# A change to a kernel

A Trainium2 kernel in raw Bass. Each change is traced through the code before it is run; then its result is given, and at the end why.

## The inputs

From the reference program:

~~~python
D_MODEL = 1024
BATCH = 1
SEQ = 256
DEPTH = 2
HEAD_DIM = 64
NSA_HEADS = 8
NSA_GROUPS = 2
NSA_HPG = NSA_HEADS // NSA_GROUPS
CMP_LEN = 32
CMP_STRIDE = 16
CMP_HIDDEN = 256
SEL_BLK = 64
N_SEL = 16
WINDOW = 512
DSA_HEADS = 8
DSA_KV_RANK = 128
IDX_HEADS = 8
IDX_DIM = 64
DSA_TOPK = 256
DIFF_HEADS = 8
DIFF_DIM = 64
D_FF = 4 * D_MODEL
NUM_BUCKETS = 32
MAX_DISTANCE = 128
REL_HEADS = NSA_HEADS + DSA_HEADS
QBLK = 128
N_EVEN = (DEPTH + 1) // 2
N_ODD = DEPTH // 2
ALPHA = (2 * DEPTH) ** 0.25
BETA = (8 * DEPTH) ** -0.25
NEG_INF = -1e30
BIG = 1e9
EPS = 1e-5
NSA_Q = NSA_HEADS * HEAD_DIM
NSA_KV = 2 * NSA_GROUPS * HEAD_DIM
NSA_GATE = NSA_HEADS * 3
DSA_Q = DSA_HEADS * HEAD_DIM
EVEN_SIZES = (NSA_Q, NSA_KV, NSA_KV, NSA_KV, NSA_GATE, DSA_Q, DSA_KV_RANK, IDX_HEADS * IDX_DIM, IDX_DIM, IDX_HEADS)
EVEN_IN = sum(EVEN_SIZES)
EVEN_OUT = NSA_Q + DSA_HEADS * HEAD_DIM
ODD_IN = 3 * DIFF_HEADS * 2 * DIFF_DIM
ODD_OUT = DIFF_HEADS * 2 * DIFF_DIM
DEPTH_2 = 1
CONV_W = 5
def setup_inputs(seed=0):
    out = dict(first_inputs(seed))
    for name, value in second_inputs(seed + 1).items():
        if name != "x":
            out[name + "_2"] = value
    return out
def setup_inputs(seed=0):
    import zlib
    import numpy as np
    out = dict(_drawn_inputs(seed))
    spreads = {}
    factors = {'nsa_pe_k': 19.988,
     'dsa_kv_norm': 8.0,
     'diff_subln': 8.0,
     'dn_out_norm_2': 11.687,
     'q_norm_2': 27.356,
     'k_norm_2': 27.284,
     'norm_mix_post_2': 3.6,
     'norm_mlp_pre_2': 13.642,
     'norm_mlp_post_2': 51.804}
    for name, (base, spread) in spreads.items():
        noise = np.random.default_rng([zlib.crc32(name.encode()), seed]).standard_normal(out[name].shape)
        drawn = base * np.exp(spread * noise) if base else spread * noise
        out[name] = __import__('jax').numpy.asarray(drawn.astype(out[name].dtype))
    for name, factor in factors.items():
        out[name] = (out[name] * factor).astype(out[name].dtype)
    return out
~~~

## The kernel

This version passes the check below. Parts that the changes do not touch are left out, as marked.

~~~python
import math
from contextlib import ExitStack
from functools import partial
import numpy as np
import concourse.bass as bass
from concourse import mybir
F32 = mybir.dt.float32
F32R = mybir.dt.float32r
ALU = mybir.AluOpType
ACT = mybir.ActivationFunctionType
AX_X = mybir.AxisListType.X
ROOTS = "natural_log_exp_and_others"
P = 128
D = 1024
KT = D // P
# ... lines 16 to 31 left out
HALF = 64
# ... lines 33 to 36 left out
CW = SLOT // KT
# ... lines 38 to 57 left out
    at = np.where(dist >= 0, t5_bucket(dist), NUM_BUCKETS)
    return np.ascontiguousarray(rows[at].transpose(0, 2, 1))
def square_masks():
# ... lines 61 to 63 left out
    j = i // HALF * HALF + np.arange(HALF)[None, :]
# ... lines 65 to 79 left out
COLUMNS = (("ident", P), ("c", KT), ("ada_b", 96), ("ln_g", 4 * KT), ("ln_b", 4 * KT), ("mix_pre", KT),
           ("mlp_pre", KT), ("subln", 1), ("dn_norm", 1), ("pe_k", 16), ("pe_v", 16), ("conv", 60))
COL_AT = {}
for _name, _n in COLUMNS:
    COL_AT[_name] = (sum(n for _, n in COLUMNS[:len(COL_AT)]), _n)
N_COLS = sum(n for _, n in COLUMNS)
# ... lines 86 to 92 left out
class Signal:
# ... lines 94 to 99 left out
    def stage(self, name):
        if name not in self.sems:
            self.sems[name] = self.ctx.enter_context(self.nc.semaphore(f"{self.engine}_{name}"))
# ... lines 103 to 113 left out
    def at(self, *name):
        return self.told.get(name, (None, 1)) if self.counting else self.told[name]
# ... lines 116 to 127 left out
    def at(self, name, times=1):
        return self.sems.get(name), 16 * times
# ... lines 130 to 136 left out
    def take(self, e, name, signal, *told, hold=False):
        i = self.free.pop(0)
        if self.emptied[i] is not None:
            of, what = self.emptied[i]
            e.wait_ge(*of.at(*what))
        self.emptied[i] = (signal, told)
        self.by_name[name] = i
        if not hold:
            self.free.append(i)
        return self.t[i]
# ... lines 147 to 158 left out
        self.at, self.top = 0, 0
    def take(self, name, *shape, rows=P, dtype=F32, at=None):
        n = int(np.prod(shape))
        if at is None:
            at, self.at = self.at, self.at + -(-n // 8) * 8
        assert self.base + 4 * (at + n) <= self.end, (name, at, n, (self.end - self.base) // 4)
        self.top = max(self.top, at + n)
        t = self.nc.alloc_sbuf_tensor_at(name, [P, n], dtype, offset=self.base + 4 * at)
        a = t[0:rows, :]
        if len(shape) == 2:
            return a.rearrange("p (a b) -> p a b", a=shape[0])
        if len(shape) == 3:
            return a.rearrange("p (a b c) -> p a b c", a=shape[0], b=shape[1])
        return a
# ... lines 173 to 181 left out
    for step in range(N_UP + LAG):
# ... lines 183 to 200 left out
WIDTH = {"nsa_w2_k": HALF, "nsa_w2_v": HALF, "nsa_w1_k": 256, "nsa_w1_v": 256}
def piece_shape(piece):
    name, _, kind, *at_n = piece
    return (P, KT, sum(at_n[1::2])) if kind == "cols" else (P, at_n[1], WIDTH.get(name, D))
def raw_name(key):
    return "raw_" + (key if isinstance(key, str) else "_".join(str(k) for k in key))
# ... lines 207 to 213 left out
        at, n = at_n
        w = w[:, at * n:at * n + n, :]
    return np.ascontiguousarray(w).reshape(P, -1)
def program(nc, I, out):
    ctx = ExitStack()
    with ctx:
        mem = Memory(nc)
        pe, act, vec, pool = (Signal(nc, ctx, n) for n in ("tensor", "scalar", "vector", "gpsimd"))
        landed = Landed(nc, ctx)
        ps = Banks(nc, ctx)
# ... lines 224 to 228 left out
        c_act = mem.take("c_act", KT)
        c_exp = mem.take("c_exp", KT)
# ... lines 231 to 236 left out
        n_hl = KT * L2 + KT * SEQ
# ... lines 238 to 253 left out
        hH, hL = x_split = halves(0, KT, SEQ)
        oH, oL = halves(KT * L2, KT, SEQ)
        uH, uL = oH, oL
        spare_at = mem.at
        n_tok = mem.take("n_tok", QT, D)
        y_tmp = mem.take("y_tmp", QT, D)
        hT = mem.take("hT", KT, SEQ)
# ... lines 261 to 264 left out
        ada_cols = mem.take("ada_cols", 4, KT)
        mod_cols = mem.take("mod_cols", 2, KT)
# ... lines 267 to 275 left out
        raw = mem.take("raw", 4, SEQ)
# ... lines 277 to 283 left out
        ckvT = mem.take("ckvT", SEQ)
        iw = mem.take("iw", QT, 8)
        kvn_row = mem.take("kvn_row", P, at=relu_at + 864)
        top8 = mem.take("top8", QT, 8)
        gel = mem.take("gel", 2, 2, 30)
        kcT = mem.take("kcT", 2, NCMP)
        v_cmp = mem.take("v_cmp", 2, HALF)
        pc = mem.take("pc", QT * 8, 32)
        w_uv = mem.take("w_uv", 512)
        pcT = mem.take("pcT", 2, SEQ)
        ukT = mem.take("ukT", 4, P)
        NB = 4
        zb = mem.take("zb", NB, UC, at=spare_at)
        pT = mem.take("pT", NB, UC, at=spare_at + NB * UC)
        sq = mem.take("sq", QT, P, at=spare_at + 2 * NB * UC)
        bc = mem.take("bc", QT * 8, NCMP, at=spare_at + 2 * NB * UC + 256)
        blk = mem.take("blk", 2, 16, 32, at=spare_at)
# ... lines 301 to 308 stand in the diff
        relu = mem.take("relu", 2, UC, at=ln_at + 2 * UC)
        olat = mem.take("olat", 2, SEQ, at=ln_at + 4 * UC)
        cst = mem.take("cst", 4, QT * 8, at=relu_at)
        ust = mem.take("ust", NB, 8, at=relu_at + 64)
        dbias = mem.take("dbias", 2, UC, at=relu_at + 96)
        highs.append(mem.take("high2", SLOT, dtype=F32R, at=phase_base + 4640))
        lows.append(mem.take("low2", SLOT, dtype=F32R, at=phase_base + 4640 + SLOT))
        late_at = phase_base + 160
        LATE = 9
        all_masks = mem.take("masks", 6 * P + (2 * JOIN + 1) * HALF, at=late_at)
        masks = all_masks[:, 0:6 * P].rearrange("p (a b) -> p a b", a=6)
        half_masks = all_masks[:, 6 * P:].rearrange("p (a b) -> p a b", a=2 * JOIN + 1)
        after = late_at + (6 + 2 * LEVELS) * P
        a_log_row, dtb_row = mem.take("a_log_row", 8, at=after), mem.take("dtb_row", 8, at=after + 8)
        qk_norm_row = mem.take("qk_norm_row", 2, 64, at=after + 16)
        rope = mem.take("rope", 3, 64, at=after + 144)
        meta_x = mem.take("meta_x", D, rows=META, at=after + 336)
# ... lines 326 to 339 left out
        ada = lambda l, j: [("ada", l, j, 0), ("ada", l, j, 1)]
        raw_ = lambda *name: [("raw", name if len(name) > 1 else name[0])]
# ... lines 342 to 348 left out
        LOADS = [
            *ada(0, 0), *ada(0, 2), *ada(0, 1), *ada(0, 3), *raw_("kv"), *w(0, 1, 2), *ada(0, 4), ("ada", 0, 5, 0),
            *raw_("cmp", 0, 0), *raw_("cmp", 0, 1), *raw_("cmp", 1, 0), ("ada", 0, 5, 1), *raw_("cmp", 1, 1), ("ada", 0, 6, 0),
            *w(3), *raw_("ksv"), *raw_("vwg"), *w(4), ("ada", 0, 6, 1), ("ada", 0, 7, 0), *w(5), ("ada", 0, 7, 1), *w(6),
            ("ada", 0, 8, 0), *w(7), ("ada", 0, 8, 1), *w(8), *ada(0, 9), *w(9, 10, 11),
            *mlp_loads(MLP0, {2 + 2 * i: a for i, a in enumerate(
                [ada(0, 10), ada(0, 11), *[ada(1, j) for j in range(10)]])}),
            *w(*range(OD, MLP1)),
            *mlp_loads(MLP1, {2: ada(1, 10), 4: ada(1, 11)}),
            *w(IN2, IN2 + 1, IN2 + 2), *raw_("ba"), *w(*range(IN2 + 3, OUT2 + 4)), *w(*range(MLP2, MLP2 + 2 * N_UP))]
        o_lands = [mem.take(f"o_land{i}", KT, SEQ, at=split_at[i] + KT * L2) for i in range(2)]
        LANDS = {"o_high": o_lands[0], "o_low": o_lands[1], "x_tok": x_tok, "hT": hT}
        LAND_OF = ("o_high", "o_low", "x_tok", "o_high", "o_low", "x_tok", "o_high", "o_low", "x_tok", "hT")
        BY_SELF = {("ada", 0, 4 + i // 2, i % 2): (name, LAND_OF[:i].count(name) + 1) for i, name in enumerate(LAND_OF)}
        LAND_BEFORE = {item: [o for o in BY_SELF if BY_SELF[o] == (name, nth - 1)] for item, (name, nth) in BY_SELF.items()}
        LOAD_AT = {item: k for k, item in enumerate(LOADS)}
        RING = [item for item in LOADS if item not in BY_SELF]
        RING_AT = {item: k for k, item in enumerate(RING)}
        def item_shape(item):
            if item[0] == "ada":
                return (P, 4, 512)
            return piece_shape(WEIGHTS[item[1]] if item[0] == "w" else RAW[item[1]])
        def source(item):
            if item[0] == "ada":
                return I["ada_halves"][item[1], item[2], item[3]]
            if item[0] == "raw":
                return I[raw_name(item[1])][:, :]
            return I["chunks"][item[1], :, 0:int(np.prod(item_shape(item)[1:]))]
        def in_ring(item):
            if item in BY_SELF:
                t = LANDS[BY_SELF[item][0]].rearrange("p a b -> p (a b)")
                return shaped(t, item_shape(item))
            return shaped(ring[RING_AT[item] % SLOTS], item_shape(item))
        def ring_part(item):
            if item in BY_SELF:
                return in_ring(item).rearrange("p a b -> p (a b)")
            return ring[RING_AT[item] % SLOTS][:, 0:int(np.prod(item_shape(item)[1:]))]
        def ring_landed(item):
            if item in BY_SELF:
                return landed.at("by_" + BY_SELF[item][0], BY_SELF[item][1])
            k = RING_AT[item]
            return landed.at(f"ring{k % SLOTS}", k // SLOTS + 1)
        def low_made(c):
            return vec.at("low", c)
# ... lines 393 to 399 stand in the diff
            e.wait_ge(*ring_landed(("w", c)))
            if BEFORE[c] >= 0:
                e.wait_ge(*pe.at("used", BEFORE[c]))
            e.activation(weights(c)[0], in_ring(("w", c)), ACT.Copy).then_inc(*act.up("high", c))
        def lower_weights(e, c):
            high, low = weights(c)
            e.wait_ge(*act.at("high", c))
            e.tensor_tensor(low, in_ring(("w", c)), high.bitcast(F32), ALU.subtract).then_inc(*vec.up("low", c))
        def split_mm(e, out_, a, b, start, stop):
            (ah, al), (bh, bl) = a, b
            e.matmul(out_, ah, bh, start=start, stop=False)
            e.matmul(out_, ah, bl, start=False, stop=False)
            return e.matmul(out_, al, bh, start=False, stop=stop)
        def feature_product3(e, w, c0, src, toks, out_):
            for k in range(KT):
                last = split_mm(e, out_, (w[0][:, k, c0:c0 + P], w[1][:, k, c0:c0 + P]),
                                (src[0][:, k, toks], src[1][:, k, toks]), k == 0, k == KT - 1)
            return last
        def token_product3(e, w, n_cols, src, toks, out_):
            for k in range(KT):
                last = split_mm(e, out_, (src[0][:, k, toks], src[1][:, k, toks]),
                                (w[0][:, k, 0:n_cols], w[1][:, k, 0:n_cols]), k == 0, k == KT - 1)
# ... lines 422 to 430 left out
                last = e.matmul(out_, src[:, k, toks], w[:, k, c0:c0 + n_cols], start=k == 0, stop=k == n - 1)
            return last
        def rsqrt(e, dst, src, scale, eps, *told):
            n = src.shape[0]
            e.activation(dst, src, ACT.Ln, bias=eps[0:n, 0:1], scale=scale).then_inc(*act.up())
            e.wait_ge(*act.now())
            e.activation(dst, dst, ACT.Exp, scale=-0.5).then_inc(*act.up(*told))
        def keep_running(e, n, *name):
            if n:
                b = ps.take(e, ("idle", *name), pe, "idle", *name)
                for _ in range(n):
                    m = e.matmul(b[:, 0:P], ident, ident, start=True, stop=True)
                m.then_inc(*pe.up("idle", *name))
        def idle_products(e, b, n):
            for _ in range(n):
                e.matmul(b[:, 0:P], ident, ident, start=True, stop=True)
# ... lines 447 to 452 stand in the diff
            for k in range(4):
                m = e.matmul(b[32 * k:32 * k + 32, :], c_wide[:, 4 * kc + k, :], w_[:, k, :], start=kc == 0, stop=kc == 1)
            m.then_inc(*pe.up("ada", 0, j, kc))
        def ada_parts(e, j):
            n = ADA_N[0, j]
            e.wait_ge(*pe.at("ada", 0, j, 1))
            if n >= 2:
                e.wait_ge(*pe.at("ada_sum", n - 2))
            e.activation(ada_acc[:, n % 2, :], ps.of(("parts", j))[:, :], ACT.Copy).then_inc(*act.up("ada", 0, j, 1))
        def ada_op(e, l, j, i):
            n, kc, k = ADA_N[l, j], i // 4, i % 4
            acc, w_ = ada_acc[:, n % 2, :], in_ring(("ada", l, j, kc))
            c_ = c_act[:, i:i + 1]
            if k == 0:
                e.wait_ge(*ring_landed(("ada", l, j, kc)))
            if i == 0:
                e.wait_ge(*pe.at("ada_sum", n - 2))
                e.tensor_scalar(acc, w_[:, k, :], c_, None, ALU.mult).then_inc(*vec.up("ada_op", l, j, i))
            else:
                e.wait_ge(*vec.at("ada_op", l, j, i - 1))
                e.scalar_tensor_tensor(acc, w_[:, k, :], c_, acc, ALU.mult, ALU.add).then_inc(*vec.up("ada_op", l, j, i))
            if k == 3:
                vec.also("ada", l, j, kc)
        def ada_half(e, l, j, kc):
            for k in range(4):
                ada_op(e, l, j, 4 * kc + k)
        def ada_sum(e, l, j):
# ... lines 480 to 486 stand in the diff
                for i in range(4):
                    m = e.matmul(b[:, i:i + 1], acc[:, i * P:(i + 1) * P], ones[:, 0:1], start=True, stop=True)
            m.then_inc(*pe.up("ada_sum", n))
        def ada_put(e, l, j):
            n, part, half = ADA_N[l, j], j // 2, j % 2
            b = ps.of(("ada", n))
            e.wait_ge(*pe.at("ada_sum", n))
            if part in (2, 5):
                rows = gate_rows[:, part // 3, half_cols(half)]
                e.wait_ge(*landed.at(f"gate{part // 3}", l + 1))
                e.scalar_tensor_tensor(rows, b[:, :], 1.0, rows, ALU.add, ALU.add).then_inc(*vec.up("ada_put", n))
            else:
                which = {0: 0, 1: 1, 3: 2, 4: 3}[part]
                e.tensor_tensor(ada_cols[:, which, half * 4:half * 4 + 4], b[:, 0:4], col("ada_b", l * 48 + j * 4, 4),
                                ALU.add).then_inc(*vec.up("ada_put", n))
        def gate_load(e, l, g):
# ... lines 503 to 507 left out
        def modulation(e, sub, ln, *told):
# ... lines 509 to 515 left out
            e.tensor_tensor(mod_cols[:, 1, :], mod_cols[:, 0, :], col("ln_b", ln * KT, KT), ALU.mult).then_inc(*vec.up())
# ... lines 517 to 519 left out
            e.tensor_tensor(mod_cols[:, 0, :], mod_cols[:, 0, :], col("ln_g", ln * KT, KT), ALU.mult).then_inc(*vec.up(*told))
        HALVES = (slice(0, HALF), slice(HALF, P))
# ... lines 522 to 528 left out
        def compress_tensor(e, kv):
            b = ps.take(e, ("hidden", kv), act, "hid_part", kv)
            for lc in range(2):
                w_ = in_ring(("raw", ("cmp", kv, lc)))
                e.wait_ge(*ring_landed(("raw", ("cmp", kv, lc))))
# ... lines 534 to 539 left out
                m.then_inc(*pe.up("raw", ("cmp", kv, lc)))
# ... lines 541 to 549 left out
        def ev_tensor(e):
            e.wait_ge(*landed.at("cols"))
            e.wait_ge(*vec.at("ones"))
            e.wait_ge(*vec.at("c_wide"))
            for n, j in enumerate((0, 2, 1, 3)):
                ps.take(e, ("parts", j), act, "ada", 0, j, 1)
                for kc in range(2):
                    ada_products(e, j, kc)
                keep_running(e, 8 if n < 3 else 3, "parts", j)
                ada_sum(e, 0, j)
# ... lines 560 to 562 left out
            w_ = in_ring(("raw", "kv"))
            e.wait_ge(*ring_landed(("raw", "kv")))
            for i in range(2):
# ... lines 566 to 568 left out
                for t in range(QT):
                    for k in range(4 * i, 4 * i + 4):
                        m = e.matmul(ps.of(("kv", t))[:, 0:P + 8 + HALF], hT[:, k, tok(t)], w_[:, k, :], start=k == 0, stop=k == KT - 1)
            m.then_inc(*pe.up("raw", "kv"))
            for i in range(2):
                e.wait_ge(*vec.at("h", i))
            project(e, 0, "raw")
# ... lines 576 to 583 left out
            for t in range(QT):
                m = e.transpose(b[0:HALF, tok(t)], ik_tok[:, t, :], ident)
            m.then_inc(*pe.up("ik"))
            project(e, 2, "iq1")
            ada_sum(e, 0, 4)
# ... lines 589 to 599 left out
            ada_sum(e, 0, 5)
            w_ = in_ring(("raw", "ksv"))
            b = ps.take(e, "ks", act, "ks")
            e.wait_ge(*ring_landed(("raw", "ksv")))
# ... lines 604 to 607 left out
            m.then_inc(*pe.up("raw", "ksv"))
            project(e, 3, "kw", 1)
            w_ = in_ring(("raw", "vwg"))
            b = ps.take(e, "vwg", act, "gates_in")
            e.wait_ge(*ring_landed(("raw", "vwg")))
            for t in range(QT):
                m = token_product(e, w_, 0, P + 24, hT, tok(t), b[:, t * 160:t * 160 + P + 24])
            m.then_inc(*pe.up("raw", "vwg"))
            project(e, 4, "q0")
            ada_sum(e, 0, 6)
            b = ps.take(e, "kc", act, "kc")
            e.wait_ge(*landed.at("w2", 2))
            e.wait_ge(*vec.at("gelu"))
            for i in range(2):
                m = e.matmul(b[0:HALF, 0:30], w2[:, 0, i, :], gel[:, 0, i, :], start=i == 0, stop=i == 1)
            m.then_inc(*pe.up("raw", "w2k"))
            b = ps.take(e, "vc", act, "vc")
            for g in range(2):
                for i in range(2):
                    m = e.matmul(b[0:NCMP, HALVES[g]], gel[:, 1, i, g * NCMP:(g + 1) * NCMP], w2[:, 1, i, :],
                                 start=i == 0, stop=i == 1)
            m.then_inc(*pe.up("raw", "w2v"))
            project(e, 5, "q1")
            e.wait_ge(*act.at("q1", 1))
            e.wait_ge(*act.at("kc"))
# ... lines 633 to 659 left out
        def ev_scalar(e):
# ... lines 661 to 663 left out
            for i, (js, mine) in enumerate((((0, 2), range(0, 4)), ((1, 3), range(4, 6)))):
                for j in js:
                    ada_parts(e, j)
# ... lines 667 to 678 left out
            e.wait_ge(*pe.at("raw", "kv"))
# ... lines 680 to 687 left out
            for t in range(QT):
                e.activation(ik_tok[:, t, :], ps.of(("kv", t))[:, P + 8:P + 8 + HALF], ACT.Copy).then_inc(
                    *(act.up("ik_tok") if t else act.up()))
            for i in range(2):
                e.wait_ge(*pe.at("product", "raw", i))
                for g in range(2):
                    s_ = ps.of(("raw", i))[HALVES[g], :]
                    e.activation(raw[0:HALF, 2 * i + g, :], s_[:, 0:SEQ], ACT.Copy).then_inc(*act.up())
                    c = e.activation(raw[HALF:P, 2 * i + g, 0:SEQ - 1], s_[:, 1:SEQ], ACT.Copy)
                    c.then_inc(*(act.up("raw", i) if g else act.up()))
# ... lines 698 to 702 left out
            e.activation(ikT[0:HALF, :], ps.of("ik")[0:HALF, 0:SEQ], ACT.Copy).then_inc(*act.up())
            e.activation(ikT[HALF:P, :], ps.of("ik")[0:HALF, 0:SEQ], ACT.Copy).then_inc(*act.up("ik"))
            pair_copy(e, iqT, "iq1", 2)
            for kv in range(2):
                e.wait_ge(*pe.at("raw", ("cmp", kv, 1)))
# ... lines 708 to 720 left out
            e.wait_ge(*pe.at("raw", "ksv"))
# ... lines 722 to 727 left out
            e.wait_ge(*pe.at("raw", "vwg"))
# ... lines 729 to 736 left out
            e.wait_ge(*pe.at("raw", "w2k"))
            for half in range(2):
                c = e.activation(kcT[HALVES[half], :, :], ps.of("kc")[0:HALF, 0:30].rearrange("p (g n) -> p g n", g=2),
                                 ACT.Copy)
                c.then_inc(*(act.up("kc") if half else act.up()))
            e.wait_ge(*pe.at("raw", "w2v"))
            for base in range(0, P, 32):
                c = e.activation(v_cmp[base:base + NCMP, :, :],
                                 ps.of("vc")[0:NCMP, 0:2 * HALF].rearrange("p (g n) -> p g n", g=2), ACT.Copy)
# ... lines 746 to 761 left out
        def ev_vector(e):
# ... lines 763 to 767 left out
            e.tensor_scalar(c_exp, col("c", 0, KT), -EXP_MAX, None, ALU.max).then_inc(*vec.up("c_exp"))
# ... lines 769 to 773 left out
            e.tensor_tensor(c_act, col("c", 0, KT), c_exp, ALU.mult).then_inc(*vec.up())
            e.memset(c_wide, 0.0).then_inc(*vec.up())
            e.wait_ge(*vec.now())
            e.tensor_copy(c_wide[:, :, 0], c_act).then_inc(*vec.up("c_wide"))
            e.memset(blk, 0.0).then_inc(*vec.up("blk_zero"))
            for i in range(2):
                half = slice(4 * i, 4 * i + 4)
                ada_put(e, 0, i)
                ada_put(e, 0, 2 + i)
# ... lines 783 to 802 left out
            e.wait_ge(*act.at("raw", 1))
            e.wait_ge(*vec.at("blk_zero"))
            for kv in range(2):
                pe_ = col("pe_v" if kv else "pe_k", 0, 16)
                for g in range(2):
                    even = raw[:, 2 * kv + g, :].rearrange("p (n l j) -> p l n j", l=8, j=2)[:, :, :, 0]
# ... lines 809 to 816 left out
            ada_put(e, 0, 4)
# ... lines 818 to 830 left out
            ada_put(e, 0, 5)
# ... lines 832 to 841 left out
            ada_put(e, 0, 6)
# ... lines 843 to 951 left out
        def head_out_scalar(e, i, name, stage):
            e.wait_ge(*pe.at(*name))
            if stage == "nsa" and i == 0:
                e.wait_ge(*vec.at("ada", 0, 7, 1))
# ... lines 956 to 1007 left out
        def two_values_tensor(e, d):
            h, branch = NSA[2 * d]
            g, c0, i = h // 4, BRANCH[branch][1], h // 2
            v_ = lambda t: v_sw[:, t, c0 + g * HALF:c0 + (g + 1) * HALF]
# ... lines 1012 to 1029 left out
        def attention_tensor(e):
            for d in range(8):
# ... lines 1032 to 1034 left out
                if d == 0:
                    project(e, 6, "dq0")
                    turn_compressed(e)
                    ada_sum(e, 0, 7)
                elif d < 3:
                    if d == 1:
                        e.wait_ge(*low_made(7))
                    b = ps.take(e, ("dq1", d - 1), act, "dq1", d - 1)
                    feature_product3(e, weights(7), (d - 1) * P, x_split, ALL, b[:, 0:SEQ]).then_inc(
                        *pe.up("product", "dq1", d - 1))
                    if d == 2:
                        pe.also("used", 7)
                elif d < 7:
                    js = (2 * d - 6, 2 * d - 5)
                    for j in js:
                        ps.take(e, ("ql", j), act, "ql", j)
                    if d == 3:
                        e.wait_ge(*act.at("dq1", 1))
# ... lines 1053 to 1058 stand in the diff
                    unit_turn_tensor(e, 2 * d - 2, pool)
            e.wait_ge(*act.at("ql", 7))
            sparse_logits_tensor(e, 0)
            unit_turn_tensor(e, 13, pool)
            sparse_logits_tensor(e, 1)
            two_values_tensor(e, 6)
            out_begin(e, "y0")
            e.wait_ge(*vec.at("o", "nsa", 1))
            out_step(e, "y0", EV_OUT, heads_of(0), True)
            for r in range(2):
                unit_turn_tensor(e, 14 + r, pool)
            for step in range(2, 8 + 4):
                if step < 8:
                    sparse_logits_tensor(e, step)
                if step == 2:
                    two_values_tensor(e, 7)
# ... lines 1075 to 1082 stand in the diff
                h = step - 3
                if 0 <= h < 8:
                    b, p_ = ps.take(e, ("olat", h), act, "olat", h), pT_of(DSA0 + h)
                    e.wait_ge(*act.at("pT", DSA0 + h))
                    e.matmul(b[:, 0:SEQ], ckv[:, 0, :], p_[:, 0:SEQ], start=True, stop=False)
                    e.matmul(b[:, P:SEQ], ckv[:, 1, :], p_[:, SEQ:UC], start=False, stop=True).then_inc(
                        *pe.up("values", DSA0 + h))
                h = step - 4
                if h >= 0:
                    pair = ("heads", 4 + h // 2)
                    if h % 2 == 0:
                        ps.take(e, pair, vec, "o", "dsa", 4 + h // 2, hold=True)
                        if h == 0:
                            e.wait_ge(*landed.at("w_uv"))
                    e.wait_ge(*act.at("olat", h))
                    e.matmul(ps.of(pair)[HALVES[h % 2], 0:SEQ], w_uv[:, h * HALF:(h + 1) * HALF], olat[:, h % 2, :],
                             start=True, stop=True).then_inc(*pe.up("project", h))
# ... lines 1100 to 1106 stand in the diff
            def turn_copy(u):
                unit_turn_scalar(e, u, slot_free(u, pe, "values"))
            for d in range(8):
                if d >= 2:
                    turn_copy(2 * d - 3)
                unit_logits_scalar(e, 2 * d)
                if d == 5:
                    round_weights(e, EV_OUT)
                if 3 <= d < 7:
                    for j in (2 * d - 6, 2 * d - 5):
                        e.wait_ge(*pe.at("ql", j))
                        e.activation(qlatT[:, j, :], ps.of(("ql", j))[:, 0:SEQ], ACT.Copy).then_inc(*act.up("ql", j))
                if d >= 1:
                    if d < 3:
                        e.wait_ge(*pe.at("product", "dq1", d - 1))
                        e.activation(dqT[:, d + 1, :], ps.of(("dq1", d - 1))[:, 0:SEQ], ACT.Copy, scale=SCALE).then_inc(
# ... lines 1123 to 1128 stand in the diff
                if d >= 3 and d % 2:
                    head_out_scalar(e, (d - 3) // 2, ("heads", (d - 3) // 2), "nsa")
            turn_copy(13)
            unit_logits_scalar(e, DSA0)
            unit_logits_scalar(e, DSA0 + 1)
            round_weights(e, EV_OUT + 1)
            turn_copy(14)
            turn_copy(15)
            for step in range(2, 8 + 4):
                if step == 2:
                    head_out_scalar(e, 3, ("heads", 3), "nsa")
                if step < 8:
                    unit_logits_scalar(e, DSA0 + step)
                h = step - 2
                if 0 <= h < 8:
                    turn_copy(DSA0 + h)
                if step in (3, 8):
# ... lines 1146 to 1159 left out
            e.max(top8[:, t, :], taken[:, c]).then_inc(*vec.up("top", r, t))
        def select_replace(e, r, t):
            c = PARTS[t][1]
            e.wait_ge(*vec.at("top", r, t))
            e.match_replace(taken[:, c], top8[:, t, :], taken[:, c], REPLACED).then_inc(*vec.up("taken", r, t))
        def attention_vector(e):
            def coefficient(u):
                if u < 0:
                    return
                st = st_of(u)
                e.wait_ge(*act.at("e", u))
                if u >= DSA0:
                    e.reciprocal(st[:, 4:6], st[:, 2:4]).then_inc(*vec.up("coef", u))
                    return
                h, branch = NSA[u]
                e.reciprocal(st[:, 4:6], st[:, 2:4]).then_inc(*vec.up("sums", u))
# ... lines 1176 to 1185 stand in the diff
                        e.wait_ge(*vec.at("z", DSA0 + h - 2))
                    e.tensor_tensor(dbias[:, h % 2, 0:P], bias[:, 8 + h, P:SEQ], taken[:, 0:P], ALU.add).then_inc(
                        *vec.up("dbias", h))
            def sparse_logits_vector(h):
                e.wait_ge(*vec.at("dbias", h))
                e.wait_ge(*pool.at("dbias", h))
                unit_logits_vector(e, DSA0 + h, dbias[:, h % 2, 0:P], dbias[:, h % 2, P:UC],
                                   slot_free(DSA0 + h, pe, "turn"))
            for u in range(len(NSA)):
                h = NSA[u][0]
                unit_logits_vector(e, u, bias[:, h, P:SEQ], bias[:, h, :], slot_free(u, pe, "turn"))
                if u == 2:
                    e.wait_ge(*pool.at("isc"))
                    e.tensor_copy(taken, isc).then_inc(*vec.up("taken", -1, 0))
                    vec.also("taken", -1, 1)
                rounds = SELECTS.get(u, ())
                for r, t in rounds:
                    select_largest(e, r, t)
                coefficient(u - 1)
                for r, t in rounds:
                    select_replace(e, r, t)
                if u == 1:
# ... lines 1208 to 1213 stand in the diff
                    e.tensor_scalar(taken, taken, -1e38, 1.0, ALU.is_le, ALU.subtract).then_inc(*vec.up("chosen"))
                    e.wait_ge(*vec.at("chosen"))
                    e.tensor_scalar(taken, taken, -NEG, None, ALU.mult).then_inc(*vec.up("mask"))
                if u % 4 == 3 and u >= 7:
                    head_out_vector(e, u // 4 - 1, ("heads", u // 4 - 1), "nsa")
            e.wait_ge(*vec.at("mask"))
            mask_bias(0)
            mask_bias(1)
            for h in range(2):
# ... lines 1223 to 1230 stand in the diff
                if step == 2:
                    head_out_vector(e, 3, ("heads", 3), "nsa")
                if step < 8:
                    sparse_logits_vector(step)
# ... lines 1235 to 1251 stand in the diff
                e.tensor_tensor(dbias[:, h % 2, P:UC], bias[:, 8 + h, :], taken[:, P:UC], ALU.add).then_inc(
                    *pool.up("dbias", h))
            for u in range(DSA0 + 8):
                if u == 14:
                    e.wait_ge(*vec.at("mask"))
                    mask_bias(0)
                    mask_bias(1)
                h = u - DSA0 + 2
                if 2 <= h < 8:
                    e.wait_ge(*vec.at("z", DSA0 + h - 2))
                    mask_bias(h)
                unit_scale_gpsimd(e, u)
        def features_tensor(e, tag, t, src, by, rows=P, ready=None):
            for i in range(2):
                b = ps.take(e, ("T", tag, t, i), by[i], "h_put", tag, t, i)
                e.wait_ge(*(ready or (act, vec)[i]).at("normed", tag, t))
# ... lines 1268 to 1287 left out
        def feature_high(e, by, tag, t, i, dst, halves_, at, rows=P):
# ... lines 1289 to 1291 left out
        def feature_low(e, tag, t, i, dst, halves_, at, rows=P):
# ... lines 1293 to 1374 left out
        def mlp_tensor(e, tag, base, between, beside={}):
            u_of = lambda i: [(uH[:, i % US * KW + k, :], uL[:, i % US * KW + k, :]) for k in range(KW)]
            for step in range(N_UP + LAG):
# ... lines 1378 to 1392 left out
                if step in between:
                    ada_sum(e, *between[step])
# ... lines 1395 to 1420 left out
        def mlp_vector(e, tag, base, tmp, between, beside={}):
            end = len(WEIGHTS)
            lower_weights(e, base + 2)
            for step in range(N_UP + LAG):
# ... lines 1425 to 1432 left out
                if step in between:
                    ada_put(e, *between[step])
# ... lines 1435 to 1447 left out
        o_tok = mem.take("o_tok", 2, 2 * SEQ, at=spare_at + 2 * NB * UC)
# ... lines 1449 to 1645 left out
        mem.at = after_cols
# ... lines 1647 to 1653 left out
        u2T = mem.take("u2T", KT, L2)
# ... lines 1655 to 1663 left out
        mem.at = two_at
        d1_at = [split_at[i // 4] + i % 4 * 512 for i in range(8)] + [split_at[i // 2] + KT * L2 + i % 2 * 512 for i in range(4)]
        first_bufs = [{n: mem.take(f"d0_{n}", 4, P) for n in BUFS},
                      {n: mem.take(f"d1_{n}", 4, P, at=d1_at[i]) for i, n in enumerate(BUFS)}]
        assert mem.at <= two_at + KT * L2 + D + 12 * (L2 + 4)
        early_at = [RING_ENDS[(RING_AT["w", OUT2 + 2] + d) % SLOTS] - SLOT for d in range(2)]
        late_bufs = [RING_ENDS[(RING_AT["w", OUT2 + 4] + d) % SLOTS] - SLOT for d in range(2)]
        last_bufs = [{**{n: mem.take(f"d{d}_{n}_last", 4, P, at=early_at[d] + i * 512) for i, n in enumerate(("a", "aT", "w"))},
                      **{n: mem.take(f"d{d}_{n}_last", 4, P, at=late_bufs[d] + i * 512) for i, n in enumerate(("x", "xT", "bek", "qdec"))},
                      "bv": mem.take(f"d{d}_bv_last", 4, P, at=after_cols + 8 * L2 + d * 512),
                      "qk": first_bufs[d]["qk_last"]} for d in range(2)]
        meta_bufs = [{**{n: mem.take(f"d{d}_{n}_meta", 4, META, at=early_at[d] + 3 * 512 + i * 64)
# ... lines 1676 to 1681 left out
        mem.at = phase_base + 4640
# ... lines 1683 to 1696 left out
        mem.at = after_cols
        n_end = mem.take("n_end", QT, D)
        h_end = mem.take("h_end", KT, SEQ)
# ... lines 1700 to 1704 left out
        wH, wL = halves(0, KT, L2)
# ... lines 1706 to 1709 left out
        mix_pre = col("mix_pre", 0, KT)
# ... lines 1711 to 1804 left out
        def in_tensor(e, axial):
# ... lines 1806 to 1818 left out
            w_ = in_ring(("raw", "ba"))
            e.wait_ge(*ring_landed(("raw", "ba")))
# ... lines 1821 to 1823 left out
            m.then_inc(*pe.up("raw", "ba"))
# ... lines 1825 to 1901 left out
        def in_vector(e, axial):
# ... lines 1903 to 1923 left out
            e.wait_ge(*pe.at("raw", "ba"))
# ... lines 1925 to 1969 left out
        def steps_of(axial, n):
            for _ in range(n):
                next(axial)
# ... lines 1973 to 1981 left out
        def by_half(b, rows, n, at=0, groups=4):
            return b[rows, at:at + groups * HALF].rearrange("p (g c) -> p g c", g=groups)[:, :, 0:n]
        def halves_of(k, B, C, real, back):
# ... lines 1985 to 1987 left out
            w = B["w"].rearrange("p a b -> p (a b)")[:, 0:4 * HALF].rearrange("p (g c) -> p g c", g=4)
            return HALVES, HALVES[back], HALVES[1 - back], x, w
        before = {(0, 0): (0, 2), (0, 1): (0, 0), (1, 1): (1, 2), (1, 0): (1, 1)}
        def delta_tensor(e, d, t, first):
            C, back, cols_, real, v_ = of_chunk(d, t)
            k = (d, t)
            B, S = buf[k], state[d]
            n_levels = LEVELS if real else 4
            M1 = masks[0:C, back, 0:C]
            parts, near, far, xs, ws = halves_of(k, B, C, real, back)
            N = HALF if real else C
            at = lambda h: slice(h * HALF, h * HALF + N)
# ... lines 2000 to 2033 left out
            for l in range(1, n_levels):
                b = ps.take(e, ("w", k, l), vec, "w", k, l)
                e.wait_ge(*vec.at("x", k, l - 1))
                for h in range(4):
                    if l == JOIN:
                        m = e.matmul(b[far, at(h)], B["aT"][near, h, far], xs[near, h, :], start=True, stop=True)
                    else:
                        for r in parts:
# ... lines 2042 to 2047 left out
                for h in range(4):
# ... lines 2049 to 2051 left out
                    if l < n_levels - 1:
                        for r in parts:
                            e.matmul(b[r, at(h)], xs[r, 4 + h, :], ws[r, h, :], start=True, stop=True)
                    for r in parts:
# ... lines 2056 to 2163 left out
        def delta_vector(e, d, t, first):
# ... lines 2165 to 2170 left out
            parts, near, far, xs, ws = halves_of(k, B, C, real, back)
            N = HALF if real else C
# ... lines 2173 to 2197 left out
            for r in parts:
# ... lines 2199 to 2204 left out
            for r in parts:
# ... lines 2206 to 2212 left out
            for l in range(1, n_levels):
# ... lines 2214 to 2226 left out
                elif l == JOIN - 1:
                    e.tensor_tensor(xs[near, 0:4, :], xs[near, 0:4, :], by_half(b, near, N), ALU.subtract).then_inc(*vec.up("x", k, l))
                    for r in parts:
                        e.tensor_tensor(B["xT"][r, :, r], xs[r, 4:8, :], by_half(b, r, N, 4 * HALF), ALU.subtract).then_inc(*vec.up())
                    vec.also("xT", k, l)
                elif l == n_levels - 1:
                    e.tensor_tensor(xs[:, 4:8, :], xs[:, 4:8, :], by_half(b, slice(0, C), N, 4 * HALF), ALU.subtract).then_inc(
# ... lines 2234 to 2263 left out
        def beside_axial(chunks, axial):
            live, waiting, n = [], list(CHUNKS), 0
            while live or waiting:
# ... lines 2267 to 2270 left out
                for i, c in enumerate(live):
                    if next(c, "end") != "end":
                        left.append(c)
                    while done * len(live) < steps * (i + 1):
                        next(axial, None)
# ... lines 2276 to 2278 left out
            for _ in axial:
# ... lines 2280 to 2494 left out
        def end_scalar(e):
            mlp_pre = col("mlp_pre", 0, KT)
# ... lines 2497 to 2539 left out
        def end_vector(e):
# ... lines 2541 to 2565 left out
            feature_puts(e, vec, "y2", 1, 1, h_end, P, col("mlp_pre", 0, KT), None, P)
# ... lines 2567 to 2662 left out
            if ln:
                e.wait_ge(*vec.at("x", ("y0", "m0", "y1")[ln - 1], QT - 1))
            else:
                e.wait_ge(*vec.at("o", "dsa", 7))
            for i, name in enumerate(("ln_g", "ln_b")):
                e.dma_start(ln_rows[:, i, :], I[name][ln // 2, ln % 2].partition_broadcast(P)).then_inc(*landed.up("ln_rows"))
        def early_loads(e):
            e.dma_start(hT[:, 0:4, :], I["xT"][:, 0:4, :]).then_inc(*landed.up("xT"))
        def second_loads(e):
            e.dma_start(hT[:, 4:8, :], I["xT"][:, 4:8, :]).then_inc(*landed.up("xT"))
            e.dma_start(kvn_row, I["dsa_kv_norm"][0].partition_broadcast(P)).then_inc(*landed.up("kvn"))
        def mixer_loads(e):
            e.dma_start(bias, I["bias_by_distance"][:, :, :]).then_inc(*landed.up("bias"))
            e.dma_start(ukT, I["ukT"][:, :, :]).then_inc(*landed.up("bias"))
            e.dma_start(w_uv, I["dsa_w_uv"][0].rearrange("r h d -> r (h d)")).then_inc(*landed.up("w_uv"))
            e.dma_start(lam, I["diff_lam"][0].rearrange("a d -> (a d)").partition_broadcast(P)).then_inc(*landed.up("lam"))
        def compression_loads(e):
# ... lines 2680 to 2686 stand in the diff
            e.wait_ge(*pe.at("out", "y1", QT - 1))
            e.dma_start(all_masks, I["square_masks"][:, :]).then_inc(*landed.up("late"))
            e.dma_start(a_log_row, I["a_log_2"][0].rearrange("a b -> (a b)").partition_broadcast(P)).then_inc(*landed.up("late"))
            e.dma_start(dtb_row, I["dt_bias_2"][0].rearrange("a b -> (a b)").partition_broadcast(P)).then_inc(*landed.up("late"))
            e.dma_start(qk_norm_row[:, 0, :], I["q_norm_2"][0].partition_broadcast(P)).then_inc(*landed.up("late"))
            e.dma_start(qk_norm_row[:, 1, :], I["k_norm_2"][0].partition_broadcast(P)).then_inc(*landed.up("late"))
            e.dma_start(meta_x, I["meta_tokens_2"][:, :]).then_inc(*landed.up("late"))
            for t in range(3):
                r = TT_ROWS[t]
                e.dma_start(rope[0:r, t, :], I["rope_tables"][t * P:t * P + r, :]).then_inc(*landed.up("late"))
        def post_mix_load(e):
            for d in range(2):
                e.wait_ge(*pe.at("s", (d, 2)))
            e.dma_start(post_mix, I["norm_mix_post_2"][0].partition_broadcast(P)).then_inc(*landed.up("post"))
        def post_mlp_load(e):
            e.wait_ge(*vec.at("dn", 1))
            e.dma_start(post_mlp, I["norm_mlp_post_2"][0].partition_broadcast(P)).then_inc(*landed.up("post"))
        BESIDE = {2: early_loads, 4: second_loads, LOAD_AT["ada", 0, 5, 0]: lambda e: gate_load(e, 0, 0), LOAD_AT["ada", 0, 6, 1]: compression_loads, LOAD_AT["ada", 0, 8, 0]: mixer_loads,
                  LOAD_AT["w", MLP0 + 2]: residual_load, LOAD_AT["w", 8]: lambda e: gate_load(e, 0, 1),
                  LOAD_AT["w", MLP0 + 4]: lambda e: row_loads(e, 0), LOAD_AT["w", OD + 4]: lambda e: row_loads(e, 1),
                  LOAD_AT["ada", 1, 4, 0]: lambda e: gate_load(e, 1, 0), LOAD_AT["ada", 1, 10, 0]: lambda e: gate_load(e, 1, 1),
# ... lines 2708 to 2712 left out
        def sync(e):
            e.dma_start(cols_t, I["columns"][:, :]).then_inc(*landed.up("cols"))
            for k, item in enumerate(LOADS):
                if k in BESIDE:
                    BESIDE[k](e)
                if item in BY_SELF:
                    if item == ("ada", 0, 8, 1):
                        e.wait_ge(*pe.at("raw", "vwg"))
                    for before in LAND_BEFORE[item]:
                        e.wait_ge(*vec.at(*before))
                    e.dma_start(ring_part(item), source(item)).then_inc(*landed.up("by_" + BY_SELF[item][0]))
                    continue
                n = RING_AT[item]
                if n >= SLOTS:
                    e.wait_ge(*ring_free(RING[n - SLOTS]))
                if item in DELTA_ENDS:
                    e.wait_ge(*DELTA_ENDS[item]())
                e.dma_start(ring_part(item), source(item)).then_inc(*landed.up(f"ring{n % SLOTS}"))
# ... lines 2731 to 2750 left out
def prepare(inputs):
# ... lines 2752 to 2754 left out
    arrays["xT"] = np.ascontiguousarray(np.asarray(inputs["x"])[0].T.reshape(KT, P, SEQ).transpose(1, 0, 2))
# ... lines 2756 to 2764 left out
    ada = np.asarray(inputs["ada_w"]).reshape(2, 2, 4, P, 12, 512)
    arrays["ada_halves"] = np.ascontiguousarray(ada.transpose(0, 4, 1, 3, 2, 5)).reshape(2, 12, 2, P, SLOT)
# ... lines 2767 to 2779 left out
~~~

## The check

Each version is built for the chip and then run in the instruction-level simulator with its race detector on. The run must end, and the outputs must be finite and agree with the reference within bounds. A version can fail by a data race, a semaphore race, a deadlock, NaN or inf, wrong values, a read of memory that it has not written, or a refusal by the build. The simulator fills memory that was never written with NaN and refuses most reads of bytes that still belong to an earlier tile. The race detector takes semaphore waits and drains, with what follows from them, as order. Queue order serves between TensorE's matmuls and transposes, except in the row-tile case below; on another engine it does not order a compute instruction's write after an earlier compute instruction's read, whatever the distance. It also counts as data races, when nothing orders them, two engines on one PSUM bank and 32-partition quadrant, reads included; two matmuls from different row tiles of one tiling mode into one bank and quadrant; and two Pool instructions in which different Q7 cores both read or both write the same 16 partitions, the cores being counted from each operand's start partition. A wait on an engine's compute instruction covers its earlier compute instructions. Most reads of SBUF or PSUM bytes last written under another tensor's name are refused, padding included.

## Change 1, to the kernel above

~~~diff
--- before.py
+++ after.py
@@ -301,8 +301,8 @@
         hid = mem.take("hid", 2, 120, at=spare_at + 1024)
         hid_part = mem.take("hid_part", 2, SEQ, at=spare_at + 1264)
         fold = mem.take("fold", 30, at=spare_at + 1776)
-        c_wide = mem.take("c_wide", KT, 32, at=spare_at + 1808)
-        w2 = mem.take("w2", 2, 2, HALF, at=spare_at + 3568)
+        c_wide = mem.take("c_wide", KT, 32, at=spare_at + 3568)
+        w2 = mem.take("w2", 2, 2, HALF, at=spare_at + 1808)
         ik_tok = mem.take("ik_tok", QT, HALF, at=spare_at + 3824)
         isc = mem.take("isc", UC, at=ln_at)
         taken = mem.take("taken", UC, at=ln_at + UC)
@@ -393,7 +393,7 @@
         def ring_free(item):
             if item[0] == "w":
                 return low_made(item[1])
-            return (pe if item[0] == "raw" or item[1] == 0 and item[2] < 4 else vec).at(*item)
+            return (pe if item[0] == "raw" or item[1] == 0 and item[2] in ON_TENSOR else vec).at(*item)
         def weights(c):
             return shaped(highs[PLACE[c]], piece_shape(WEIGHTS[c])), shaped(lows[PLACE[c]], piece_shape(WEIGHTS[c]))
         def round_weights(e, c):
@@ -447,6 +447,7 @@
         IDLE = {"y0": (0, 16, 11), "m0": (8, 16, 11), "y1": (0, 16, 11), "b2": (12, 30, 10), "y2": (4, 24, 10)}
         ADA_ORDER = [(0, 0), (0, 2), (0, 1), (0, 3), *[(0, j) for j in range(4, 12)], *[(1, j) for j in range(12)]]
         ADA_N = {a: n for n, a in enumerate(ADA_ORDER)}
+        ON_TENSOR = (0, 1, 2, 3, 8, 9)
         def ada_products(e, j, kc):
             w_, b = in_ring(("ada", 0, j, kc)), ps.of(("parts", j))
             e.wait_ge(*ring_landed(("ada", 0, j, kc)))
@@ -480,7 +481,7 @@
             n = ADA_N[l, j]
             acc = ada_acc[:, n % 2, :]
             b = ps.take(e, ("ada", n), vec, "ada_put", n)
-            e.wait_ge(*(act if l == 0 and j < 4 else vec).at("ada", l, j, 1))
+            e.wait_ge(*(act if l == 0 and j in ON_TENSOR else vec).at("ada", l, j, 1))
             if j // 2 in (2, 5):
                 m = e.matmul(b[:, :], ones, acc, start=True, stop=True)
             else:
@@ -1053,6 +1054,12 @@
                     for j in js:
                         e.matmul(ps.of(("ql", j))[:, 0:SEQ], ukT[HALVES[j % 2], j // 2, :], dqT[HALVES[j % 2], j // 2, :],
                                  start=True, stop=True).then_inc(*pe.up("ql", j))
+                if d in (3, 5):
+                    ps.take(e, ("parts", 8 + d // 4), act, "ada", 0, 8 + d // 4, 1)
+                    for kc in range(2):
+                        ada_products(e, 8 + d // 4, kc)
+                if d in (4, 6):
+                    ada_sum(e, 0, 8 + d // 5)
                 if d >= 2:
                     two_values_tensor(e, d - 2)
                 if d >= 1:
@@ -1075,8 +1082,6 @@
                 h = step - 2
                 if 0 <= h < 8:
                     unit_turn_tensor(e, DSA0 + h, pool)
-                if step == 6:
-                    ada_sum(e, 0, 8)
                 if step == 3:
                     e.wait_ge(*vec.at("o", "nsa", 3))
                     out_step(e, "y0", EV_OUT + 1, heads_of(1), False)
@@ -1100,7 +1105,6 @@
                     if h % 2:
                         pe.also(*pair)
                         ps.give(pair)
-            ada_sum(e, 0, 9)
             e.wait_ge(*vec.at("o", "dsa", 7))
             out_tail(e, "y0", (EV_OUT + 2, EV_OUT + 3), (heads_of(2), heads_of(3)))
         def attention_scalar(e):
@@ -1123,6 +1127,8 @@
                             *act.up("dq1", d - 1))
                     turn_copy(2 * d - 2)
                 unit_logits_scalar(e, 2 * d + 1)
+                if d in (3, 5):
+                    ada_parts(e, 8 + d // 4)
                 if d == 0:
                     pair_copy(e, dqT, "dq0", 0, SCALE)
                     turned_scalar(e)
@@ -1176,10 +1182,6 @@
                 e.wait_ge(*vec.at("sums", u))
                 e.tensor_tensor(st[:, 4:6], st[:, 4:6], gates[:, :, 3 * h + 1 + branch], ALU.mult).then_inc(
                     *vec.up("coef", u))
-            parts = iter([(j, i) for j in range(8, 10) for i in range(8)])
-            def modulation_part():
-                j, i = next(parts)
-                ada_op(e, 0, j, i)
             def mask_bias(h):
                 if h < 8:
                     if h >= 2:
@@ -1208,6 +1210,8 @@
                     ada_put(e, 0, 7)
                 if u == 11:
                     lower_weights(e, EV_OUT)
+                if u in (9, 13):
+                    ada_put(e, 0, 8 + u // 13)
                 if u == 14:
                     for t in range(2):
                         e.wait_ge(*vec.at("taken", 7, t))
@@ -1223,8 +1227,6 @@
                 sparse_logits_vector(h)
                 coefficient(DSA0 + h - 1)
                 mask_bias(h + 2)
-                for _ in range(2):
-                    modulation_part()
             coefficient(DSA0 + 1)
             lower_weights(e, EV_OUT + 1)
             for step in range(2, 8 + 4):
@@ -1235,17 +1237,11 @@
                 if 2 < step < 9:
                     coefficient(DSA0 + step - 1)
                 mask_bias(step + 2)
-                if step < 8:
-                    for _ in range(2):
-                        modulation_part()
-                if step == 6:
-                    ada_put(e, 0, 8)
                 if step in (3, 8):
                     lower_weights(e, EV_OUT + 2 + step // 8)
                 h = step - 4
                 if h >= 0 and h % 2:
                     head_out_vector(e, 4 + h // 2, ("heads", 4 + h // 2), "dsa")
-            ada_put(e, 0, 9)
             lower_weights(e, MLP0)
         def attention_gpsimd(e):
             def mask_bias(h):
@@ -2680,7 +2676,7 @@
             for kv in range(2):
                 e.dma_start(w2[:, kv].rearrange("p a b -> p (a b)"), I[raw_name(("w2k", "w2v")[kv])][:, :]).then_inc(*landed.up("w2"))
         def residual_load(e):
-            e.wait_ge(*vec.at("ada", 0, 8, 0))
+            e.wait_ge(*pe.at("ada", 0, 8, 0))
             for t in range(QT):
                 e.dma_start(x_tok[:, t, :], I["x"][0, tok(t), :]).then_inc(*landed.up("x_tok"))
         def late_loads(e):
~~~

### Trace

1. Hunks in order.
 - `c_wide` and `w2` swap offsets (1808 and 3568 past `spare_at`).
 - `ring_free` and `ada_sum` test `in ON_TENSOR` instead of `< 4`; `ON_TENSOR = (0, 1, 2, 3, 8, 9)` is new.
 - `attention_tensor` gets a "parts" bank and `ada_products` at d=3 and 5, and `ada_sum` at d=4 and 6. The `ada_sum` calls at step 6 and after the loop go.
 - `attention_scalar` gets `ada_parts` at d=3, 5.
 - `attention_vector` loses `modulation_part` and both late `ada_put`s, and gets `ada_put` at u=9 and 13.
 - `residual_load` waits on `pe` instead of `vec`.

2. Offsets. UC is 384, since `p_[:, SEQ:UC]` feeds the 128 columns `b[:, P:SEQ]`. Past `spare_at`: `zb` 0..1536, `pT` 1536..3072, `sq` 3072..3328, `bc` 3328..3568 (16 x 15). `c_wide` is 8*32=256 words, now 3568..3824; `ik_tok` begins at 3824. So `c_wide` lies outside all attention buffers, and can survive from the start until d=5. At its old place, `pT` would have overwritten it. `y_tmp` (2048..4096) covers it too, but that temporary belongs to the phases after the y0 output; any use of it in left-out early lines cannot be seen.

3. Does `w2`, now 1808..2064, meet a live buffer? `blk` 0..1024, `hid` 1024..1264, `hid_part` 1264..1776, `fold` 1776..1806: disjoint. `compression_loads` carries no wait, but the former occupant of those bytes, `c_wide`, has left, so the DMA has no earlier reader to follow. `pT` slots 0 and 1 do overlap. The `pT` copies come from the scalar queue in `attention_scalar`; `ev_scalar` earlier does `e.wait_ge(*pe.at("raw", "w2v"))`, the last reader of `w2`. That wait orders the overwrite.

4. Indices. Tensor: d=3 gives 8+0=8, d=5 gives 8+1=9. Sum: d=4 gives 8+4//5=8, d=6 gives 9. Vector: u=9 gives 8+9//13=8, u=13 gives 9. Scalar matches the products. Each part is produced, copied, summed and put once. `ON_TENSOR` is a closure name bound before any engine program runs, so its later position is harmless.

5. Sources of the weights. `BY_SELF` has i=8: ("ada",0,8,0) in `x_tok`, third landing; i=9: ("ada",0,8,1) in `hT`, first. Part 9 is in the ring. `ada_products` uses `in_ring` and `ring_landed`, which handle both forms. `LAND_BEFORE` for (0,8,0) is the second `x_tok` item, (0,6,1), still signalled by vec. No entry names part 8 as predecessor. `hT` is loaded after `pe.at("raw","vwg")`, as before.

6. Who frees the sources? `residual_load` overwrites `x_tok`; its reader is now the tensor engine, and `pe.up("ada", 0, j, kc)` is what it waits for. Ring slots of part 9 are freed through `ring_free`, now `pe.at("ada",0,9,kc)`. Matching names exist. `hT` is next rewritten after the y0 output, whose matmuls stand later on the tensor queue; the Trainium skill's TensorE page says matmuls complete in program order.

7. Accumulator slots. n=8 uses `ada_acc[:,0]`, n=9 slot 1. `ada_parts` waits for `ada_sum` n-2, i.e. 6 and 7, so the scalar write follows the tensor reads, and these followed the vector writes. Next, n=10 starts with `ada_op` i=0 waiting on `pe.at("ada_sum", 8)`; that sum waited on `act.at("ada",0,8,1)` through the changed test. Both handovers between engines are ordered.

8. Matmuls: four outputs of 32 partitions at 0, 32, 64, 96, K=128 each, so column tiles within one row tile; start at kc=0, stop at kc=1. The PSUM page's zero region is bank x written quadrants, so each group clears only its own. All 128 partitions are written; columns 1..31 of `c_wide` are zero, so the ones product gives the true sum. `ada_parts` reads the bank after `pe.at("ada",0,j,1)`, and the next taker of that bank waits on `act` "ada",0,j,1. No bank clash.

9. Can d=3 hang? Tensor waits for (0,8,0) and (0,8,1). In `LOADS` these surround w7, which tensor needed at d=1; (0,8,1) adds only vwg. Scalar reaches `ada_parts(8)` after `turn_copy(4)` and `unit_logits_scalar(7)`. Turn 4 is issued at the end of tensor's d=3, after the products, and needs coefficient 4 from u=5. None needs `ada_parts`. Then `ada_sum` 8 at d=4 waits on a scalar instruction of d=3, and `ada_put` at u=9 waits on a sum that precedes tensor's d=4 values. The tensor work before it needs no vector step from u=9 on.

10. Can d=5 hang? Ring order: w4 w5 w6 w7 w8 a90 a91 w9. SLOTS is left out. In the tightest plausible case of two slots, a91 waits for `low_made(8)`, that is `lower_weights(EV_OUT)` at u=11. That needs scalar's `round_weights` at d=5, placed before `turn_copy(8)`, and vector past `unit_logits_vector(11)` and coefficient 10. Logits 10 and 11 should be issued at the top of d=5 (lines left out). Turn 8, which follows the products, is not needed by u=11, whose slot frees with turn 7. More slots only relax this. `head_out_vector` of u=11 comes after `lower_weights`, so it does not block it.

11. d=6: `ada_sum` 9 waits for scalar's d=5 `ada_parts`; `ada_put` at u=13 needs logits 13 (top of d=6) and this sum. Bank rotation: the two extra banks are emptied by scalar d=3/5 and vector u=9/13, each reachable before a wrap of the rotating banks closes on itself. The extra takes wait on the bank of ("dq1", 1) and then on one another's, whose emptiers come earlier.

12. Removed vector work: `modulation_part` signalled vec "ada",0,8/9. The printed users (`ring_free`, `ada_sum`, `residual_load`) are all changed; `head_out_scalar` waits on part 7, still vector's. `ada_put` of 8 and 9 writes `ada_cols[:,3]`; `modulation` for the MLP reads it much later, under waits in left-out lines, and an earlier write only eases them.

13. Weighing: no fault found. The riskiest new access is the tensor read of `c_wide` at d=5, long after its write; the line `at=spare_at + 3568`, just after `bc` ends, closes it. Second is `w2` beneath `pT`, closed by the w2v wait. Residual risk lies in unseen waits and the bank rotation. The forecast is a pass.

Verdict before the run: it passes the check (chance of passing: 83 in 100).

### Result

The version passed the check. It also gave the right result on a Trainium2 chip.

## Why change 1 passed

A near version read memory that it had not written, or went out of bounds:

~~~text
RuntimeError: Attempt to read data for sbuf tensor c_wide_112 (id: 69) accessed memory that's potentially conflicting with
  - pT_105 (line 166, 
~~~

From that version to this one:

~~~diff
--- before.py
+++ after.py
@@ -302,6 +302,6 @@
         hid_part = mem.take("hid_part", 2, SEQ, at=spare_at + 1264)
         fold = mem.take("fold", 30, at=spare_at + 1776)
-        c_wide = mem.take("c_wide", KT, 32, at=spare_at + 1808)
-        w2 = mem.take("w2", 2, 2, HALF, at=spare_at + 3568)
+        c_wide = mem.take("c_wide", KT, 32, at=spare_at + 3568)
+        w2 = mem.take("w2", 2, 2, HALF, at=spare_at + 1808)
         ik_tok = mem.take("ik_tok", QT, HALF, at=spare_at + 3824)
         isc = mem.take("isc", UC, at=ln_at)
~~~

Parts 8 and 9 of the first layer's modulation now run on TensorE inside `attention_tensor`, at `d in (3, 5)`. There `ada_products` reads `c_wide[:, 4 * kc + k, :]`, a tile the vector engine writes only at the start. The easiest break is that the attention buffers reuse its bytes before those reads.

The line that keeps it right is `c_wide = mem.take("c_wide", KT, 32, at=spare_at + 3568)`. It takes 8 x 32 = 256 words, 3568 to 3824. With `UC` at 384, inferred from the slices, `zb` and `pT` end at 3072, `sq` at 3328, `bc` at 3568, and `ik_tok` starts at 3824.

In the near version `c_wide` sat at 1808 to 2064, inside `pT` (1536 to 3072). The message names exactly that pair: a read of `c_wide_112` conflicting with `pT_105`. By d=3 scalar had written probabilities over it. The rule, that most reads of bytes last written under another tensor's name are refused, comes from the stated check and the message.

`w2` takes the vacated bytes; its last reader signals `("raw", "w2v")`, and scalar waits on that before it copies into `pT`.

The trace in hindsight. The forecast was right. Step 2 decided it: it summed the attention tiles and placed `c_wide` between `bc` and `ik_tok`. Step 3 closed the other half of the swap. The ring order in step 10 holds: `LOADS` puts ("ada", 0, 7, 1) and others between w4 and w8, but those are in `BY_SELF` and so not in `RING`. The result settles the doubts left in steps 2, 10 and 11 for this check: the early use of `y_tmp`, the value of `SLOTS`, and the bank rotation, all resting on left-out lines.

To carry over. When work that reads an early scratch tile is moved into a later phase, sum the offsets of that phase's tiles against the scratch tile's bytes, and check that whatever moves into the vacated bytes is read out before the later phase writes them.
